# A change to a kernel

A Trainium2 kernel in Tile. Each change is traced through the code before it is run; then its result is given, and at the end why.

## The inputs

From the reference program:

~~~python
D_MODEL = 1024
BATCH = 1
SEQ = 512
DEPTH = 1
HEAD_DIM = 64
N_RWKV_HEADS = 8
RWKV_WIDTH = N_RWKV_HEADS * HEAD_DIM
DECAY_LORA = 64
AAA_LORA = 64
GATE_LORA = 128
GN_EPS = 64e-5
N_Q_HEADS = 8
N_KV_HEADS = 2
Q_PER_KV = N_Q_HEADS // N_KV_HEADS
ATTN_WIDTH = N_Q_HEADS * HEAD_DIM
KV_WIDTH = N_KV_HEADS * HEAD_DIM
WINDOW = 128
BLOCK = 128
RWKV_COLS = 3 * RWKV_WIDTH + DECAY_LORA + AAA_LORA + GATE_LORA
ATTN_COLS = ATTN_WIDTH + 2 * KV_WIDTH
IN_COLS = RWKV_COLS + ATTN_COLS
MIX_WIDTH = RWKV_WIDTH + ATTN_WIDTH
D_FF = 2816
NORM_EPS = 1e-5
kernel_name = 'hymba_rwkv7_swa_sink_macaron'
_first_inputs = setup_inputs
_narrow_inputs = setup_inputs
~~~

The reference program's inputs, by name, type and shape:

~~~text
x: float32 [1, 512, 1024]
norm_ffn1: float32 [1, 1024]
ffn1_gate: float32 [1, 1024, 2816]
ffn1_up: float32 [1, 1024, 2816]
ffn1_down: float32 [1, 2816, 1024]
norm_mix: float32 [1, 1024]
w_in: float32 [1, 1024, 2560]
b_in_attn: float32 [1, 768]
rwkv_shift_mix: float32 [1, 1792]
rwkv_w0: float32 [1, 512]
rwkv_w2: float32 [1, 64, 512]
rwkv_a0: float32 [1, 512]
rwkv_a2: float32 [1, 64, 512]
rwkv_g2: float32 [1, 128, 512]
rwkv_k_k: float32 [1, 512]
rwkv_k_a: float32 [1, 512]
rwkv_r_k: float32 [1, 8, 64]
rwkv_ln_w: float32 [1, 512]
rwkv_ln_b: float32 [1, 512]
attn_sinks: float32 [1, 8]
w_out: float32 [1, 1024, 1024]
norm_ffn2: float32 [1, 1024]
ffn2_gate: float32 [1, 1024, 2816]
ffn2_up: float32 [1, 1024, 2816]
ffn2_down: float32 [1, 2816, 1024]
norm_final: float32 [1024]
~~~

## The kernel

This version passes the check below. Parts that the changes do not touch are left out, as marked.

~~~python
import math
from contextlib import ExitStack
import concourse.bass as bass
import concourse.tile as tile
from concourse import mybir
F32 = mybir.dt.float32
F32R = mybir.dt.float32r
AF = mybir.ActivationFunctionType
ALU = mybir.AluOpType
AX = mybir.AxisListType
P = 128
S = 512
D = 1024
ND = D // P
F = 2816
NF = F // P
C = 64
NC = S // C
# ... lines 19 to 23 left out
LATE = ("wa", "gl", "k0", "r0", "k1")
PE, ACT, DVE = mybir.EngineType.PE, mybir.EngineType.Activation, mybir.EngineType.DVE
POOL, SP = mybir.EngineType.Pool, mybir.EngineType.SP
# ... lines 27 to 36 stand in the diff
         (("pre", 4), "normalize", "norm_mix", (6, 7)),
         (("side", 2), "lora", 0), (("side", 3), "lora", 1), (("side", 4), "lora", 2), (("side", 5), "lora", 3),
         (("side", 13), "bk_nat", 0), (("side", 14), "bk_nat", 1), (("side", 15), "bk_nat", 2), (("side", 16), "bk_nat", 3),
         (("post", 10), "prep_bonus", 0), (("post", 13), "prep_bonus", 1), (("post", 14), "prep_bonus", 2), (("post", 15), "prep_bonus", 3)]
OUTW = 4
MAN1 = {PE, POOL, SP}
STEPS = dict(z="chain_z", zd="evac_z", u="chain_u", uv="evac_uv", ud="evac_ud", s="chain_s", n="state", o="chain_o", oe="evac_o",
             v="values", ve="evac_v", b="below", sc="scores", m="scores_max", w="weigh", we="weigh_end", wa="weigh_act", wd="weigh_dve",
             t="turn", te="evac_t", a="apply", ah="att_high", al="att_low", av="attn_values", vn="evac_vn", bp="bonus", bo="bonus_out",
# ... lines 46 to 51 left out
w.3.0 n.1.1 z.2 w.3.1 gb.2 b.3 te.2 sc.4 we.3 wd.3.1 g.0 zd.2 m.4.0 wa.3.0 u.2 m.4.1 ge.0 t.3 ah.1 uv.2 w.4.0 sc.6 al.1
gb.0 ud.2 s.2 w.4.1 m.6.0 o.2 a.2 n.2.0 oe.2 v.3 ah.2 we.4 te.3 n.2.1 z.3 m.6.1 wa.4.0 b.4 ve.3 al.2 sc.5 wd.4.1 zd.3
w.6.0 u.3 m.5.0 a.3 w.6.1 uv.3 t.4 m.5.1 ah.3 ud.3 s.3 we.6 te.4 al.3 o.3 n.3.0 sc.7 w.5.0 n.3.1 z.4 wa.6.0 m.7.0 b.5
w.5.1 wd.6.1 a.4 m.7.1 zd.4 t.6 oe.3 we.5 ah.4 wd.5.1 w.7.0 u.4 al.4 bp.1 uv.4 te.6 g.1 wd.5.0 w.7.1 bo.1 t.5 ud.4
we.7 s.4 wd.7.0 te.5 o.4 wd.7.1 a.6 oe.4 n.4.0 ge.1 a.5 n.4.1 ah.6 q.1 t.7 al.6 ah.5 b.6 wh.0 gb.1 z.5 al.5 te.7 var.1 ux
wl.0 q.0 a.7 zd.5 var.0 u.5 ah.7 wo.1.0 wh.1 al.7 uv.5 ns.1 s.5 ud.5 wl.1 ht.1 o.5 wo.1.1 n.5.0 oe.5 q.2 n.5.1 z.6 mg.1
b.7 wo.3.0 zd.6 var.2 xa.1 u.6 ns.0 wo.3.1 uv.6 ns.2 ud.6 s.6 xa.3 mh.1 o.6 n.6.0 ht.0 oe.6 ht.2 n.6.1 wo.0.0 mg.2 z.7
mg.0 mh.2 wo.0.1 zd.7 ml.2 mh.0 u.7 ml.1 wh.2 wo.2.0 xa.0 ud.7 wl.2 o.7 wo.2.1 oe.7 ml.0 q.3 wo.5.0 var.3 wh.3 xa.2
wl.3 wo.5.1 wo.4.0 xa.5 ns.3 wo.7.0 ht.3 wo.4.1 mg.3 wo.7.1 wh.4 xa.4 mh.3 wl.4 wo.6.0 ml.3 wo.6.1 xa.7 xa.6
"""
# ... lines 62 to 69 stand in the diff
class Ring:
    def __init__(self, pool, name, n, dt, cols=1024):
        self.t = pool.tile([P, n, cols], dt, tag=name, name=name, bufs=1)
        self.n, self.i = n, 0
    def next(self, c=None):
        t = self.t[:, self.i % self.n]
        self.i += 1
        return t.rearrange("p (k c) -> p k c", c=c) if c else t
class Stream:
    def __init__(self, net, tag, wu, wg, wd):
        self.net, self.nc, self.tag = net, net.nc, tag
        self.pieces, self.raw, self.parts, self.his = [], {}, {}, {}
        self.loaded, self.highs, self.lows = 0, 0, 0
        self.rings = {}
        def add(kind, c, m, idx, nk, n, block):
            p = Piece()
            p.kind, p.c, p.m, p.idx, p.nk, p.n, p.block, p.q = kind, c, m, idx, nk, n, block, len(self.pieces)
            self.pieces.append(p)
        rows = lambda w, r0, nk, c0, n: w[0, r0:r0 + nk * P, c0:c0 + n].rearrange("(k p) c -> p k c", p=P)
        for c in range(6):
            n = min(S, F - c * S)
            nk = 1024 // n
            for m in PRODUCTS:
                for idx in range(4 // nk):
# ... lines 94 to 103 stand in the diff
        return self.rings[k]
    def group(self, pc):
# ... lines 106 to 116 stand in the diff
        self.nc.gpsimd.dma_start(self.raw[pc.kind, pc.c, pc.idx, b], pc.block(i, j), accum_op=ALU.add)
    def add_here(self, pc, b, other):
        a, o = (self.raw[pc.kind, pc.c, pc.idx, x] for x in (b, other))
        self.nc.vector.tensor_tensor(a, a, o, ALU.add)
    def loads(self, upto, by=None):
# ... lines 122 to 138 stand in the diff
            self.his[pc.q] = raw, hi
            self.highs += 1
    def low(self, q):
        while self.lows <= min(q, len(self.pieces) - 1):
            pc = self.pieces[self.lows]
            raw, hi = self.his[pc.q]
            lo = self.ring("lo", LO, F32R).next(pc.n)[:, :pc.nk]
            self.nc.vector.tensor_tensor(lo, raw, hi.bitcast(F32), ALU.subtract)
            self.parts[pc.q] = hi, lo
# ... lines 148 to 157 stand in the diff
        self.low(q)
class Net:
    def __init__(self, ctx, tc, I, out):
        self.tc = tc; self.nc = tc.nc; self.I = I; self.out = out
        pool = lambda **k: ctx.enter_context(tc.tile_pool(**k))
        self.cp = pool(name="const", bufs=1)
        self.sm = pool(name="small", bufs=4)
        self.wp = pool(name="weights", bufs=2)
        self.t8 = pool(name="t8", bufs=1)
        self.t4 = pool(name="t4", bufs=T4)
# ... lines 168 to 172 left out
        self.ds, self.D = {}, {}
        self.dram = pool(name="dram", bufs=1, space=bass.MemoryType.DRAM)
        self.ps = pool(name="ps", bufs=4, space=bass.MemoryType.PSUM)
    def tile2(self, name, shape=(P, S), dt=F32):
        return self.t2.tile(list(shape), dt, tag="t2", name=name)
    def long2(self, name, shape=(P, S), dt=F32):
        return self.l2.tile(list(shape), dt, tag="l2", name=name)
    def tile4(self, name, shape=(P, 2, S), dt=F32):
        return self.t4.tile(list(shape), dt, tag="t4", name=name)
    def extra4(self, tag, name, shape=(P, 2, S), dt=F32):
        return self.x4.tile(list(shape), dt, tag=tag, name=name, bufs=3 if tag == "sc" else 2)
    def tile8(self, name, shape=(P, 4, S), dt=F32):
        return self.t8.tile(list(shape), dt, tag="t8", name=name)
    def psum(self, name, shape=(P, S)):
        return self.ps.tile(list(shape), F32, tag="ps", name=name)
    def psum2(self, name, shape=(P, 2, S)):
        return self.ps.tile(list(shape), F32, tag="ps2", name=name, bufs=2)
    def small(self, name, n, kind=""):
        return self.sm.tile([P, n], F32, tag=f"s{n}{kind}", name=name)
# ... lines 192 to 199 left out
    def consts(self):
        nc, I = self.nc, self.I
        cp = self.cp
        self.pack = cp.tile([P, PACK0], F32, name="pack0")
        self.used = 0
        self.ident = self.const(P)
        nc.gpsimd.memset(self.ident, 1.0)
        nc.gpsimd.affine_select(out=self.ident, in_=self.ident, compare_op=ALU.is_equal, fill=0.0, base=0,
                                pattern=[[-1, P]], channel_multiplier=1)
        self.ones = self.const(1)
        nc.gpsimd.memset(self.ones, 1.0)
        self.mhalf = self.const(32)
        nc.gpsimd.memset(self.mhalf, -0.5)
        raw = cp.tile([ND, P], F32, name="gain1_rows")
        nc.scalar.dma_start(raw, I["norm_ffn1"].rearrange("o (n p) -> (o n) p", p=P))
        self.gain1_rows = raw
    def first_gain(self):
        nc = self.nc
        pt = self.tp("gain1_ps", (P, S))
        nc.tensor.transpose(pt[:, :ND], self.gain1_rows, self.ident[:ND, :ND])
        self.gain1 = self.const(ND)
        nc.vector.tensor_copy(self.gain1, pt[:, :ND])
    def vectors(self):
        nc, I, cp = self.nc, self.I, self.cp
        rows = []
        def add(name, n, src, dst=None):
            rows.append((name, n, src, dst))
# ... lines 227 to 239 left out
        self.col = {}
        r = 0
        for name, k, src, dst in rows:
# ... lines 243 to 246 left out
        pt = self.tp("vec_ps", (P, S))
        nc.tensor.transpose(pt[:, :n], raw, self.ident[:n, :n])
        self.vec = self.const(n)
        nc.vector.tensor_copy(self.vec, pt[:, :n])
    def consts_mix(self):
# ... lines 252 to 286 left out
        nc.gpsimd.dma_start(self.sink, I["attn_sinks"].to_broadcast([P, 8]))
    def v(self, name, j):
        c = self.col[name] + j
        return self.vec[:, c:c + 1]
# ... lines 291 to 331 stand in the diff
        nc.vector.memset(z, 0.0)
        a = self.small("warm_a", 1)
        nc.scalar.activation(a, z[:, 0:1], AF.Copy)
        pt = self.psum("warm_ps")
        for i in range(WARM):
            nc.tensor.matmul(pt, z[:, 0:P], z, start=True, stop=True)
    def split_act(self, name, src, gain):
        nc = self.nc
        t = self.tile4("h_" + name, dt=F32R)
        if gain is None:
            nc.scalar.activation(t[:, 0], src, AF.Copy)
            nc.vector.tensor_tensor(t[:, 1], src, t[:, 0].bitcast(F32), ALU.subtract)
        else:
# ... lines 345 to 356 stand in the diff
        self.nms = self.small("nms", 4, "nms")
        nc.vector.tensor_scalar(self.nms, self.ms, -1.0, None, ALU.mult)
    def stats_spread(self):
        nc = self.nc
        pb = self.psum("rstd_ps")
        for t in range(4):
            nc.tensor.transpose(pb[:, t * P:(t + 1) * P], self.ms[:, t:t + 1].to_broadcast([P, P]), self.ident)
        self.rstd = self.tile2("rstd")
        nc.scalar.activation(self.rstd, pb, AF.Copy)
# ... lines 366 to 370 left out
    def want_high(self, i):
        name, srcs = self.plan.pop(0)
        raw, n = self.weights_load(name, srcs)
        hi, lo = (self.wp.tile([P, 8, P], F32R, tag="o" + x, name=f"{x}_{name}", bufs=OUTW) for x in ("hi", "lo"))
        self.nc.scalar.activation(hi, raw, AF.Copy)
        self.half = name, raw, hi, lo
    def want_low(self, i):
        name, raw, hi, lo = self.half
# ... lines 379 to 383 left out
    def take(self, name):
        if not self.ready:
            self.want()
        got, w = self.ready.pop(0)
        assert got == name, (got, name)
        return w
    def weights(self, name, srcs):
        raw, n = self.weights_load(name, srcs)
        if name.startswith("be"):
            hi, lo = (self.tile4(f"{c}_{name}", (P, 8, P), F32R) for c in ("hi", "lo"))
        else:
            if name[0] == "o":
                hi, lo = (self.wp.tile([P, 8, P], F32R, tag="o" + x, name=f"{x}_{name}", bufs=OUTW) for x in ("hi", "lo"))
            else:
                hi, lo = (self.wsplit.next(P) for x in range(2))
# ... lines 399 to 406 left out
        for dst, src in srcs:
# ... lines 408 to 423 left out
        self.plan = []
        add = lambda name, srcs: self.plan.append((name, srcs))
# ... lines 426 to 434 left out
        for src in range(2):
# ... lines 436 to 440 left out
    def mm3(self, ps, w, k, a, first, last):
        nc = self.nc
        hi, lo = w
        ah, al = a if isinstance(a, list) else (a[:, 0], a[:, 1])
        nc.tensor.matmul(ps, hi[:, k], ah, start=first, stop=False)
        nc.tensor.matmul(ps, hi[:, k], al, start=False, stop=False)
        nc.tensor.matmul(ps, lo[:, k], ah, start=False, stop=last)
    def cols(self, w, c0, n=P):
        return w[0, :, c0:c0 + n].rearrange("(k p) c -> p k c", p=P)
# ... lines 450 to 456 stand in the diff
        return self.ps.tile(list(shape), F32, tag="tp", name=name, bufs=2)
    def operand_turn(self, x, t, h, gain):
        nc = self.nc
        pt = self.tp(f"xt{self.ftag}{t}{h}")
        for j in range(4):
            nc.tensor.transpose(pt[:, j], x[:, h * S + j * P:h * S + (j + 1) * P], self.ident)
        g = gain[:, 4 * h:4 * h + 4].unsqueeze(2).to_broadcast([P, 4, P])
        nc.vector.tensor_tensor(self.xg[t // 2][h][:, :, (t % 2) * P:(t % 2 + 1) * P], pt, g, ALU.mult)
    def operand_sum(self, m, eng=None):
        eng = eng or self.nc.gpsimd
        (a11, a12), (a21, a22) = self.xg
        if m == "M7":
            self.s3 = self.f.tile([P, 4, 256], F32, tag="s3", name=f"s3{self.ftag}", bufs=1)
            eng.tensor_tensor(self.s3, a11, a21, ALU.subtract)
        elif m == "M6":
            eng.tensor_tensor(a21, a22, a21, ALU.subtract)
            eng.tensor_tensor(a11, a11, a21, ALU.add)
        elif m == "M3":
            eng.tensor_tensor(a12, a11, a12, ALU.subtract)
    def operand_split(self, m, t=None):
        (a11, a12), (a21, a22) = self.xg
        src = {"M1": a11, "M7": None, "M2": a12, "M6": a11, "M5": a21, "M3": a12, "M4": a22}[m]
# ... lines 479 to 485 stand in the diff
            src, hi, lo = src[:, :, ts], hi[:, :, ts], lo[:, :, ts]
        self.signed_split(src, hi, lo, m == "M6")
    def signed_split(self, src, hi, lo, negative):
        nc = self.nc
        if negative:
            nc.scalar.activation(hi, src, AF.Copy, scale=-1.0)
            nc.vector.scalar_tensor_tensor(lo, src, -1.0, hi.bitcast(F32), ALU.mult, ALU.subtract)
        else:
            nc.scalar.activation(hi, src, AF.Copy)
            nc.vector.tensor_tensor(lo, src, hi.bitcast(F32), ALU.subtract)
    def acc(self, name):
        return self.ps.tile([P, S], F32, tag="acc", name=name, bufs=6)
    def ffn(self, tag):
        st = self.b if tag == "b" else self.a
        self.due = []
        self.banks = {}
        self.hT = {}
        self.temps = {}
        self.gtr = Ring(self.f, "gt" + tag, 8, F32, S)
        if tag == "a":
            self.xN = self.new_rows()
# ... lines 507 to 513 stand in the diff
            if pc.kind == "gu":
                self.gu_step(st, pc)
            else:
                self.down_step(st, pc)
            while self.due and self.due[0][0] <= q:
                self.due.pop(0)[1]()
    def early(self, tag, st, q):
        for m, (a, b) in OPERANDS.items():
            if q == a:
                self.operand_sum(m)
            if q == b:
# ... lines 525 to 544 stand in the diff
        hi, lo = self.A[m]
        pieces = [p for p in st.group(pc)]
        both = len(pieces) == 1
        for i in (0, 1) if both else (pc.idx,):
            b = self.bank(f"{tag}{c}", m, i)[:, :pc.n]
            ts = slice(i * P, i * P + P)
            first, last = m in ("M1", "M7", "M2"), m in ("M3", "M4", "M2")
            k = 0
            for p in pieces:
                bh, bl = st.parts[p.q]
# ... lines 555 to 559 left out
    def mm3w(self, ps, ah, al, bh, bl, first, last):
        mm = self.nc.tensor.matmul
        mm(ps, ah, bh, start=first, stop=False, skip_group_check=True)
        mm(ps, al, bh, start=False, stop=False, skip_group_check=True)
        mm(ps, ah, bl, start=False, stop=last, skip_group_check=True)
    def bank(self, unit, m, i):
        b = {"M1": "X", "M6": "X", "M5": "X", "M3": "X", "M7": "Q", "M4": "Q", "M2": "Y"}[m]
        if m in ("M1", "M7", "M2"):
            self.banks[b, i] = self.acc(f"{b}{unit}_{i}")
        return self.banks[b, i]
    def gt(self, name):
        return self.gtr.next()
    def gu_post(self, st, pc, m, c, i):
        nc = self.nc
# ... lines 574 to 580 stand in the diff
        if m == "M2":
            nc.vector.tensor_tensor(T["M1", i], Y, T["M1", i], ALU.add)
        if m == "M5":
            g = T["M5", i]
            nc.vector.tensor_tensor(g, Q, g, ALU.add)
            nc.scalar.activation(g, g, AF.Silu, scale=nms[1])
        if m == "M3":
            g = self.gt(f"sg{u}")[:, :n]
            nc.scalar.activation(g, X, AF.Silu, scale=nms[0])
            h = T.pop(("M1", i))
            nc.vector.scalar_tensor_tensor(h, h, ms[0], g, ALU.mult, ALU.mult)
            self.due.append((pc.q + 2, lambda: self.hidden_turn(st, c, i, h, n)))
        if m == "M4":
            h = T.pop(("M6", i))
            nc.vector.tensor_tensor(h, Q, h, ALU.add)
            nc.vector.scalar_tensor_tensor(h, h, ms[1], T.pop(("M5", i)), ALU.mult, ALU.mult)
            self.due.append((pc.q + 2, lambda: self.hidden_turn(st, c, i + 2, h, n)))
    def hidden_turn(self, st, c, t, h, n):
# ... lines 599 to 704 stand in the diff
            self.nf = self.f.tile([P, D], F32, tag="nf", name="nf", bufs=1)
# ... lines 706 to 716 stand in the diff
            self.z[t] = self.f.tile([P, D], F32, tag="z", name=f"z{t}", bufs=4)
        hs = slice(h * S, h * S + S)
        x, ss = self.xN[t][:, hs], self.fs[t]
        nc.scalar.activation(self.f.tile([P, D], F32, tag="sq", name=f"fsq{t}{h}", bufs=1)[:, :S], x, AF.Square, accum_out=ss[:, h:h + 1])
        nc.vector.tensor_tensor(self.z[t][:, hs], x, self.nf[:, hs], ALU.mult)
    def last_row(self, t, h):
        nc = self.nc
        ss, z = self.fs[t], self.z[t]
        o = ss[:, 2:3]
        nc.vector.tensor_scalar(o, ss[:, 1 - h:2 - h], 1.0 / D, 1e-5, ALU.mult, ALU.add)
        nc.vector.scalar_tensor_tensor(o, ss[:, h:h + 1], 1.0 / D, o, ALU.mult, ALU.add)
        nc.gpsimd.tensor_tensor(o, o, self.mhalf[:, 0:1], ALU.pow)
        for k in range(2):
            zh = z[:, k * S:(k + 1) * S]
            if k == 0:
                nc.vector.tensor_scalar(zh, zh, o, None, ALU.mult)
            else:
# ... lines 734 to 742 stand in the diff
            self.nc.gpsimd.dma_start(self.xd[t], self.xN[t])
    def unspill(self):
        self.xN = self.new_rows()
# ... lines 746 to 752 stand in the diff
        for k in range(ND):
            self.mm3(pt, w, k, (self.xh if name in LATE else self.xn)[k], k == 0, k == ND - 1)
        return pt
    def shift(self, name, m, pt, keep=False):
        nc = self.nc
        if name in LATE:
            p = self.tile2("p_" + name)
# ... lines 760 to 763 left out
        nc.scalar.activation(o, p, AF.Copy, scale=self.omix[:, m:m + 1])
        nc.vector.scalar_tensor_tensor(o[:, 1:], p[:, :S - 1], self.v("mix", m), o[:, 1:], ALU.mult, ALU.add)
        return o
    def attn_in(self, name, pt, bias, o=None):
        nc = self.nc
        if o is None:
            o = self.kept() if "a" in KEEP else self.long2("at_" + name)
        nc.scalar.activation(o, pt, AF.Identity, bias=bias)
        return o
    def normalize(self, gain, ms):
        nc = self.nc
# ... lines 775 to 781 stand in the diff
            pt = self.psum(f"{name}{p}")
            cs = slice(p * P, (p + 1) * P)
            nc.tensor.matmul(pt, w[:, cs], x, start=True, stop=False)
            nc.tensor.matmul(pt, self.low[r, cs], x[r], start=False, stop=True)
            return pt
        pw = product("lw", slice(0, 64), self.w2, self.hw)
        s = self.keep("w", f"rate{p}")
        nc.scalar.activation(s, pw, AF.Sigmoid, bias=self.v("rwkv_w0", p))
        pa = product("la", slice(64, 128), self.a2, self.ha)
# ... lines 791 to 796 left out
        self.w2, self.a2, self.low, self.hw, self.ha = (lw(n) for n in ("w2", "a2", "low", "hw", "ha"))
        for i, (hi, src) in enumerate(((self.w2, I["rwkv_w2"][0]), (self.a2, I["rwkv_a2"][0]))):
# ... lines 799 to 805 left out
        self.L, self.Pd, self.Pi, self.rb, self.kk, self.knb, self.kn, self.rn = {}, {}, {}, {}, {}, {}, {}, {}
# ... lines 807 to 846 left out
    def prep(self, p):
# ... lines 848 to 853 left out
        kk = self.tile2(f"kk{p}")
# ... lines 855 to 860 left out
        nc.scalar.activation(a, a, AF.Identity, scale=self.v("rwkv_k_a", p), bias=self.oka[:, p:p + 1])
# ... lines 862 to 902 left out
        A = self.extra4("su", "Arel", (P, 32, 32))
# ... lines 904 to 939 left out
        py = self.psum("py", (P, 16, 32))
# ... lines 941 to 967 left out
        pt = self.bps[p] = self.psum(f"bonus{p}")
        self.bon[p] = self.rT[p]
        nc.tensor.matmul(pt, self.blk, self.bon[p], start=True, stop=True)
# ... lines 971 to 977 left out
        pt = self.gps[p] = self.psum(f"g_ps{p}")
# ... lines 979 to 984 left out
    def mixer(self):
# ... lines 986 to 1012 left out
        self.xn = []
        names = [n for n, _ in RWKV_TILES] + ["ak", "aq0", "aq1", "aq2", "aq3"]
        sol = None
        pt = None
# ... lines 1017 to 1042 left out
        with self.tc.manual_schedule(engines=MAN):
            w = self.take("in_av")
            pt = self.psum("in_ps_av")
            def part(k0, k1):
                for k in range(k0, k1):
                    self.mm3(pt, w, k, self.xn[k], k == 0, k == ND - 1)
# ... lines 1049 to 1078 left out
        return ap.rearrange("t (p r d) -> t p r d", p=4, r=2)
    def values(self, t):
        pv = self.pv[t] = self.psum(f"pv{t}", (P, 4, P))
# ... lines 1082 to 1088 stand in the diff
        V = self.V[c // 2][(c % 2) * 64:(c % 2) * 64 + 64]
        for i in range(2):
            self.nc.sync.dma_start(SU[64:128, i], V)
    def chain_begin(self):
        nc = self.nc
        self.g2 = self.kept() if "a" in KEEP else self.long2("g2")
# ... lines 1095 to 1098 left out
        self.O, self.SU, self.V, self.bps, self.gps, self.aps, self.ops, self.var, self.y = {}, {}, {}, {}, {}, {}, {}, {}, {}
        self.pz, self.pu, self.pS, self.pv, self.g, self.wo, self.wow = {}, {}, {}, {}, {}, {}, {}
        self.mixed = self.pairs("mx")
# ... lines 1102 to 1141 left out
        pc = self.PC[:, c, 4 * g:4 * g + 4].rearrange("k (p r) -> k p r", r=2).unsqueeze(3).to_broadcast([C, 2, 2, C])
# ... lines 1143 to 1155 left out
    def norm_var(self, t):
        nc = self.nc
        sq, var = self.var[t]
# ... lines 1159 to 1164 left out
    def head_turn(self, t):
        O = self.O.pop(t)
        pt = self.ops[t] = self.psum(f"oT{t}", (P, 4, P))
        for p in range(4):
            self.nc.tensor.transpose(pt[:, p], O[:, p * P:(p + 1) * P], self.ident)
    def mix_gate(self, t):
        nc = self.nc
        pt = self.ops.pop(t)
        ts = slice(t * P, (t + 1) * P)
# ... lines 1174 to 1187 left out
    def split_low(self, pairs, i, t, src):
        hi, lo = (x[:, :, t * P:(t + 1) * P] for x in pairs[i])
# ... lines 1190 to 1238 left out
    def scores_max(self, u, half):
# ... lines 1240 to 1242 left out
        for j in range(2 * half, 2 * half + 2):
            nc.vector.tensor_tensor_reduce(out=sc[:, j, :W], in0=pss[:, j, :W], in1=self.wmask[:, 2 * P - W:], op0=ALU.add,
                                           op1=ALU.max, scale=0.125, scalar=self.sink[:, h * 4 + j:h * 4 + j + 1],
                                           accum_out=m[:, j:j + 1])
# ... lines 1247 to 1273 left out
    def turn(self, u):
        nc = self.nc
        sc, W = self.sc[u][:2]
        pp = self.psum2(f"pT{u}", (P, 2, 4, P))
        for kt in range(W // P):
            for j in range(4):
                nc.tensor.transpose(pp[:, kt, j], sc[:, j, kt * P:(kt + 1) * P], self.ident)
        self.pp[u] = [pp[:, kt] for kt in range(W // P)]
    def evac_t(self, u):
        pp = self.pp.pop(u)
        both = self.t4.tile([P, 2, 4, P], F32, tag="PT", name=f"PT{u}", bufs=3)
# ... lines 1285 to 1287 left out
    def apply(self, u):
# ... lines 1289 to 1292 left out
        PT = self.PT.pop(u)
        k = len(PT)
        for kt in range(k):
            V = self.Vn[:, n + 1 - k + kt, h * 64:h * 64 + 64]
# ... lines 1297 to 1302 left out
    def out_product(self, ps, tiles, w, t, k, first, last):
        ah, al = (x[:, k % 2, t * P:(t + 1) * P] for x in tiles[k // 2])
        bh, bl = (x.rearrange("p (k m) c -> p k (m c)", k=2)[:, k % 2] for x in w)
        self.mm3w(ps, ah, al, bh, bl, first, last)
    def out_att(self, m, half):
# ... lines 1308 to 1310 left out
        for k in (2 * half, 2 * half + 1):
            self.out_product(self.wo[m], self.amix, self.wow[2 * h + half], t, k, k == 0, k == 3)
    def out_add(self, m):
        t, h = m % 4, m // 4
        x = self.xN[t][:, h * S:h * S + S]
        self.nc.vector.tensor_tensor(x, self.wo[m], x, ALU.add)
# ... lines 1317 to 1357 stand in the diff
    with ExitStack() as ctx:
        n = Net(ctx, tc, I, out)
        n.make_plan()
        man = lambda: tc.manual_schedule(engines=MAN_F)
        with tc.manual_schedule(engines=MAN1):
# ... lines 1363 to 1369 stand in the diff
                n.ffn("b")
                n.finish()
_INS = ["x", "norm_ffn1", "ffn1_gate", "ffn1_up", "ffn1_down", "norm_mix", "w_in", "b_in_attn", "rwkv_shift_mix",
        "rwkv_w0", "rwkv_w2", "rwkv_a0", "rwkv_a2", "rwkv_g2", "rwkv_k_k", "rwkv_k_a", "rwkv_r_k", "rwkv_ln_w",
        "rwkv_ln_b", "attn_sinks", "w_out", "norm_ffn2", "ffn2_gate", "ffn2_up", "ffn2_down", "norm_final"]
_OUTS = [((1, S, D), "float32")]
def kernel(**inputs):
# ... lines 1377 to 1388 left out
    for i, (shape, dtype) in enumerate(_OUTS):
        dt = _mybir.dt.from_np(_np.dtype(dtype))
        outs.append(nc.dram_tensor(f"out_{i}_dram", shape, dt, kind="ExternalOutput").ap())
# ... lines 1392 to 1396 left out
~~~

## The check

Each version is built for the chip and then run in the instruction-level simulator with its race detector on. The run must end, and the outputs must be finite and agree with the reference within bounds. A version can fail by a data race, a semaphore race, a deadlock, NaN or inf, wrong values, a read of memory that it has not written, or a refusal by the build. The simulator fills memory that was never written with NaN and refuses most reads of bytes that still belong to an earlier tile. Tile gives a tile its slot at its first write; tiles of one tag take their slots in the order in which the code first writes them, while other ready work may be reordered; a deadlock over slots is found when the kernel is built.

## Change 1, to the kernel above

~~~diff
--- before.py
+++ after.py
@@ -27,10 +27,9 @@
 MAN = {PE, ACT, DVE, POOL, SP}
 AHEAD = 2
 MAN_F = {PE, ACT, DVE, POOL, SP}
-PRODUCTS = ("M1", "M7", "M2", "M6", "M5", "M3", "M4")
-LOADS, LOADS_D, HIGH, LOW, HI, LO = 9, 5, 3, 2, 5, 4
-SUMS_AHEAD = 5
-OPERANDS = {"M2": (0, 0), "M6": (1, 2), "M5": (4, 4), "M3": (5, 6), "M4": (8, 8)}
+PRODUCTS = ("M1", "M2", "M7", "M6", "M5", "M3", "M4")
+LOADS, LOADS_D, HIGH, LOW, HI, LO = 9, 7, 3, 2, 5, 4
+OPERANDS = {"M6": (4, 5), "M5": (6, 6), "M3": (6, 7), "M4": (9, 9)}
 SUMS, NORMS, GRAM = (4, 6, 7, 9), (5, 7, 8, 10), (7, 9, 10, 12)
 BUDGET = (3, 3, 3, 3, 3, 3, 9)
 EXTRA = [(("post", 2), "normalize", "norm_mix", (0, 1, 2)), (("post", 3), "normalize", "norm_mix", (3, 4, 5)),
@@ -62,8 +61,8 @@
 RWKV_TILES = [("wa", 12), ("gl", 13), ("k0", 4), ("r0", 0), ("k1", 5), ("r1", 1), ("k2", 6), ("r2", 2), ("k3", 7), ("r3", 3),
               ("v0", 8), ("v1", 9), ("v2", 10), ("v3", 11)]
 HALVES = (slice(0, 64), slice(64, 128))
-KEEP = "rgvaVO"
-PACK0, PACK, HELD = 1024, 1792 + 768, 512 * sum({"r": 4, "v": 4, "g": 1, "e": 1, "O": 4, "V": 1, "w": 8, "k": 4, "a": 3}[x] for x in KEEP)
+KEEP = "rgvaVOe"
+PACK0, PACK, HELD = 2048, 1792 + 768, 512 * sum({"r": 4, "v": 4, "g": 1, "e": 1, "O": 4, "V": 1, "w": 8, "k": 4, "a": 3}[x] for x in KEEP)
 DECAY = math.exp(-0.5)
 class Piece:
     pass
@@ -94,10 +93,9 @@
                     add("gu", c, m, idx, nk, n, lambda i, j, c=c, n=n, nk=nk, idx=idx:
                         rows((wu, wg)[j], i * S + idx * nk * P, nk, c * S, n))
         self.first_down = len(self.pieces)
-        for m in PRODUCTS:
-            for c in range(6):
-                nk = 2 if c < 5 else 1
-                add("d", c, m, c, nk, S, lambda i, j, c=c, nk=nk: rows(wd, c * S + i * nk * P, nk, j * S, S))
+        for h in range(2):
+            for c in range(NF // 2):
+                add("d", c, None, h, 2, S, lambda i, j, c=c, h=h: rows(wd, c * 256, 2, h * S, S))
     def ring(self, k, n, dt):
         if k not in self.rings:
             self.rings[k] = Ring(self.net.f, k + self.tag, n, dt)
@@ -106,11 +104,7 @@
         return [p for p in self.pieces if (p.kind, p.c, p.m) == (pc.kind, pc.c, pc.m)]
     def tile(self, pc, b):
         n = self.net
-        if pc.kind == "gu":
-            t = self.ring("rawa", 6, F32).next(pc.n) if b[0] == "1" else self.ring("rawb", 4, F32).next(pc.n)
-        else:
-            tag = "rawd" if b[0] == "1" else "raws"
-            t = n.f.tile([P, 2, S], F32, tag=tag, name=f"r{b}{self.tag}{pc.q}", bufs=12 if b[0] == "1" else 5)
+        t = (self.ring("rawa", 6, F32) if b[0] in "1d" else self.ring("rawb", 4, F32)).next(pc.n)
         t = self.raw[pc.kind, pc.c, pc.idx, b] = t[:, :pc.nk]
         return t
     def add(self, pc, b, i, j):
@@ -122,17 +116,22 @@
         while self.loaded < min(upto, len(self.pieces)):
             pc = self.pieces[self.loaded]
             self.loaded += 1
-            b = {"M1": "11", "M7": "12", "M2": "21", "M3": "22"}.get(pc.m)
-            if b:
-                eng = self.nc.gpsimd if pc.kind == "d" and pc.m != "M3" else by or self.nc.sync
-                eng.dma_start(self.tile(pc, b), pc.block(int(b[0]) - 1, int(b[1]) - 1))
-            if pc.m == "M7":
+            by = by or self.nc.sync
+            if pc.kind == "d":
+                by.dma_start(self.tile(pc, "d"), pc.block(0, 0))
+                continue
+            early = pc.c == 0 and pc.m == "M7"
+            for b in {"M1": ["11"], "M7": ["12"] + ["22"] * early, "M2": ["21"], "M3": ["22"] * (pc.c > 0)}.get(pc.m, []):
+                by.dma_start(self.tile(pc, b), pc.block(int(b[0]) - 1, int(b[1]) - 1))
+            if pc.m == "M7" and not early:
                 self.add(pc, "12", 1, 1)
     def high(self, q):
         while self.highs <= min(q, len(self.pieces) - 1):
             self.loads(self.highs + 1)
             pc = self.pieces[self.highs]
-            b = {"M1": "11", "M5": "11", "M2": "21", "M3": "22"}.get(pc.m, "12")
+            b = {"M1": "11", "M5": "11", "M2": "21", "M3": "22", None: "d"}.get(pc.m, "12")
+            if pc.m == "M7" and pc.c == 0:
+                self.add_here(pc, "12", "22")
             raw = self.raw[pc.kind, pc.c, pc.idx, b]
             hi = self.ring("hi", HI, F32R).next(pc.n)[:, :pc.nk]
             self.nc.scalar.activation(hi, raw, AF.Copy)
@@ -148,10 +147,8 @@
             if pc.m == "M7":
                 self.add_here(pc, "12", "11")
                 self.add(pc, "11", 0, 1)
-            elif pc.m == "M6" and pc.kind == "gu":
+            elif pc.m == "M6":
                 self.add_here(pc, "12", "21")
-            elif pc.m == "M6":
-                self.add(pc, "12", 1, 0)
             self.lows += 1
     def split(self, q):
         self.high(q)
@@ -291,41 +288,42 @@
     def start(self, x):
         nc = self.nc
         self.warm()
-        xin = [self.f.tile([P, D], F32, tag="xin", name=f"xin{t}", bufs=4) for t in range(4)]
-        def load(t, h):
-            nc.sync.dma_start(xin[t][:, h * S:h * S + S], x[0, t * P:(t + 1) * P, h * S:h * S + S])
+        self.consts()
+        xin = self.xin = self.new_rows()
+        def load(h, *ts):
+            for t in ts:
+                nc.sync.dma_start(xin[t][:, h * S:h * S + S], x[0, t * P:(t + 1) * P, h * S:h * S + S])
         a = self.a = self.stream("a")
-        load(0, 0)
-        load(1, 0)
+        load(0, 0, 1)
         a.loads(2)
-        load(2, 0)
-        load(3, 0)
+        load(1, 0, 1)
         a.loads(4)
-        load(0, 1)
-        load(1, 1)
+        load(0, 2, 3)
         a.loads(6)
-        load(2, 1)
-        load(3, 1)
-        self.consts()
+        load(1, 2, 3)
         self.first_gain()
-        self.ss = self.small("ss_a", 4, "ss")
+        self.ss = self.small("ss_a", 8, "ss")
         self.operands_begin("a")
-        gain = self.gain1
-        for h in range(2):
-            for t in range(4):
-                self.operand_turn(xin[t], t, h, gain)
-                if h == 0 and t < 2:
-                    self.operand_split("M1", t)
-                if h == 0 and t == 1:
-                    a.split(0)
-                    a.split(1)
-            if h == 0:
-                self.operand_sum("M7")
-                self.operand_split("M7")
-                a.split(2)
-        for t in range(4):
-            self.row_squares(xin[t], t)
-        self.row_scales()
+        for t in range(2):
+            self.operand_turn(xin[t], t, 0, self.gain1)
+            self.operand_split("M1", t)
+        a.split(0)
+        a.split(1)
+    def start_step(self, q):
+        if q in (1, 2, 4):
+            h, ts = {1: (1, (0, 1)), 2: (0, (2, 3)), 4: (1, (2, 3))}[q]
+            for t in ts:
+                self.operand_turn(self.xin[t], t, h, self.gain1)
+        if q == 1:
+            self.operand_split("M2")
+        if q == 2:
+            self.operand_sum("M7")
+        if q == 3:
+            self.operand_split("M7")
+        if q in (4, 5, 6, 7):
+            self.row_squares(self.xin[q - 4], q - 4)
+        if q == 7:
+            self.row_scales()
     def warm(self):
         nc = self.nc
         z = self.tile2("warm", (P, S), mybir.dt.bfloat16)
@@ -345,12 +343,16 @@
             nc.scalar.activation(t[:, 0], src, AF.Copy, scale=gain)
             nc.vector.scalar_tensor_tensor(t[:, 1], src, gain, t[:, 0].bitcast(F32), ALU.mult, ALU.subtract)
         return t
-    def row_squares(self, x, t):
-        self.nc.scalar.activation(self.f.tile([P, D], F32, tag="sq", name=f"sq{t}", bufs=1), x, AF.Square,
-                                  accum_out=self.ss[:, t:t + 1])
-    def row_scales(self):
-        nc = self.nc
-        ss = self.ss
+    def row_squares(self, x, t, h=None):
+        hs = slice(0, D) if h is None else slice(h * S, h * S + S)
+        c = t if h is None else 4 * h + t
+        self.nc.scalar.activation(self.f.tile([P, D], F32, tag="sq", name=f"sq{t}{h}", bufs=1)[:, hs], x[:, hs], AF.Square,
+                                  accum_out=self.ss[:, c:c + 1])
+    def row_scales(self, halves=False):
+        nc = self.nc
+        ss = self.ss[:, 0:4]
+        if halves:
+            nc.vector.tensor_tensor(ss, ss, self.ss[:, 4:8], ALU.add)
         nc.vector.tensor_scalar(ss, ss, 1.0 / D, 1e-5, ALU.mult, ALU.add)
         self.ms = self.small("ms", 4, "ms")
         nc.gpsimd.tensor_tensor(self.ms, ss, self.mhalf[:, 0:4], ALU.pow)
@@ -450,7 +452,8 @@
     def stream(self, tag):
         return Stream(self, tag, *(self.I[f"ffn{1 + (tag == 'b')}_{w}"] for w in ("up", "gate", "down")))
     def operands_begin(self, tag):
-        self.xg = [[self.f.tile([P, 4, 256], F32, tag="xg", name=f"xg{tag}{r}{h}", bufs=4) for h in range(2)] for r in range(2)]
+        xg = [self.f.tile([P, 2, 4, 256], F32, tag="xg", name=f"xg{tag}{r}", bufs=2) for r in range(2)]
+        self.xg = [[t[:, h] for h in range(2)] for t in xg]
         self.A = {}
         self.ftag = tag
     def tp(self, name, shape=(P, 4, P)):
@@ -479,7 +482,8 @@
         if m == "M7":
             src = self.s3
         if m not in self.A:
-            self.A[m] = [self.f.tile([P, 4, 256], F32R, tag="ga", name=f"A{self.ftag}{m}{c}", bufs=14) for c in "hl"]
+            both = self.f.tile([P, 2, 4, 256], F32R, tag="ga", name=f"A{self.ftag}{m}", bufs=7)
+            self.A[m] = [both[:, c] for c in range(2)]
         hi, lo = self.A[m]
         if t is not None:
             ts = slice(t * P, t * P + P)
@@ -507,7 +511,7 @@
         n = len(st.pieces)
         for q in range(n):
             pc = st.pieces[q]
-            st.loads(min(q + LOADS, max(q + LOADS_D, st.first_down, 2 * q - st.first_down)))
+            st.loads(max(q + LOADS_D, min(q + LOADS, st.first_down)))
             st.high(q + HIGH)
             st.low(q + LOW)
             self.early(tag, st, q)
@@ -525,20 +529,19 @@
                 self.operand_split(m)
         if tag == "a" and q == 20:
             self.vectors()
-        if tag == "a" and q == len(st.pieces) - 8:
+        if tag == "a" and q == len(st.pieces) - 6:
             self.consts_mix()
-        if q == st.first_down + 3:
+        if tag == "a" and q < 8:
+            self.start_step(q)
+        fd = st.first_down
+        if q == fd + 2:
             if tag == "b":
                 self.xN = self.new_rows()
             for t in range(4):
                 self.nc.gpsimd.dma_start(self.xN[t], self.I["x"][0, t * P:(t + 1) * P] if tag == "a" else self.xd2[t])
-        for k in range(st.first_down, len(st.pieces)):
-            if q == max(k - SUMS_AHEAD, st.first_down - 2):
-                self.down_sums(st.pieces[k])
-        k = q + LOW
-        if st.first_down <= k < len(st.pieces) or q == st.first_down - 1:
-            for k in range(st.first_down, k + 1) if q == st.first_down - 1 else (k,):
-                self.down_split(st.pieces[k])
+        for k in {fd - 3: (0,), fd - 1: (1,)}.get(q, (q - fd + 2,) if q >= fd else ()):
+            if k < NF // 2:
+                self.down_split(k)
     def gu_step(self, st, pc):
         nc = self.nc
         m, c, tag = pc.m, pc.c, st.tag
@@ -574,7 +577,7 @@
         n, T = pc.n, self.temps
         X, Q, Y = (self.banks[b, i][:, :n] if (b, i) in self.banks else None for b in "XQY")
         u = f"{st.tag}{c}_{i}"
-        ms, nms = ([s[:, t:t + 1] for t in (i, i + 2)] for s in (self.ms, self.nms))
+        ms, nms = ([s[:, t:t + 1] for t in (i, i + 2)] for s in (self.ms, self.nms)) if m in ("M5", "M3", "M4") else (None, None)
         if m in ("M1", "M6", "M5"):
             T[m, i] = self.gt(f"s{m}{u}")[:, :n]
             nc.scalar.activation(T[m, i], X, AF.Copy)
@@ -599,106 +602,86 @@
         nc = self.nc
         nf = n // P
         if c not in self.hT:
-            self.hT[c] = self.f.tile([P, nf, S], F32, tag=f"hT{nf}", name=f"hT{st.tag}{c}", bufs=5 if nf == 4 else 1)
+            self.hT[c] = self.f.tile([P, 4, S], F32, tag="hT", name=f"hT{st.tag}{c}", bufs=6)[:, :nf]
         pt = self.tp(f"ht{st.tag}{c}_{t}")[:, :nf]
         for f in range(nf):
             nc.tensor.transpose(pt[:, f], h[:, f * P:(f + 1) * P], self.ident)
         nc.scalar.activation(self.hT[c][:, :, t * P:(t + 1) * P], pt, AF.Copy)
-    def down_blocks(self, c):
-        hT = self.hT[c]
-        k = hT.shape[1] // 2
-        return [[hT[:, a * k:a * k + k, r * 256:r * 256 + 256] for a in range(2)] for r in range(2)]
-    def down_sums(self, pc):
-        if pc.m not in ("M7", "M6", "M3"):
-            return
-        eng = self.nc.gpsimd
-        (a11, a12), (a21, a22) = self.down_blocks(pc.c)
-        if pc.m == "M7":
-            self.ds[pc.c] = self.f.tile([P, 2, 256], F32, tag="ds", name=f"ds{pc.q}", bufs=5)[:, :pc.nk]
-            eng.tensor_tensor(self.ds[pc.c], a11, a21, ALU.subtract)
-        elif pc.m == "M6":
-            eng.tensor_tensor(a21, a22, a21, ALU.subtract)
-            eng.tensor_tensor(a11, a11, a21, ALU.add)
-        elif pc.m == "M3":
-            eng.tensor_tensor(a12, a11, a12, ALU.subtract)
-    def down_split(self, pc):
-        (a11, a12), (a21, a22) = self.down_blocks(pc.c)
-        m = pc.m
-        src = self.ds[pc.c] if m == "M7" else {"M1": a11, "M2": a12, "M6": a11, "M5": a21, "M3": a12, "M4": a22}[m]
-        both = self.f.tile([P, 2, 2, 256], F32R, tag="dd", name=f"dd{pc.q}", bufs=5)
-        hi, lo = (both[:, x, :pc.nk] for x in range(2))
-        self.signed_split(src, hi, lo, m == "M6")
-        self.D[pc.q] = hi, lo
+    def down_split(self, k):
+        src = self.hT[k // 2][:, 2 * (k % 2):2 * (k % 2) + 2]
+        both = self.f.tile([P, 2, 2, S], F32R, tag="dd", name=f"dd{self.ftag}{k}", bufs=NF // 2)
+        self.signed_split(src, both[:, 0], both[:, 1], False)
+        self.D[k] = both
     def down_step(self, st, pc):
-        m, c, tag = pc.m, pc.c, st.tag
-        first, last = m in ("M1", "M7", "M2"), m in ("M3", "M4", "M2")
+        c, h, tag = pc.c, pc.idx, st.tag
+        last = c == NF // 2 - 1
         if c == 0:
-            for i in range(2):
-                self.bank(f"{tag}d", m, i) if first else None
-        if c == 4:
-            return
-        todo = [(p, i) for i in range(2) for p in ((st.pieces[pc.q - 1], pc) if c == 5 else (pc,))]
-        for p, i in todo:
-            b = self.bank_of(m, i)
-            hi, lo = self.D[p.q]
-            bh, bl = st.parts[p.q]
-            ts = slice(i * P, i * P + P)
-            for kk in range(p.nk):
-                self.mm3w(b, hi[:, kk, ts], lo[:, kk, ts], bh[:, kk], bl[:, kk], first and p.c == 0 and kk == 0, last and p.c == 5)
-        if c == 5:
-            for i in range(2):
-                self.down_post(m, i)
-        if m == "M4":
+            self.da = [self.acc(f"d{tag}{h}{t}") for t in range(4)]
+        both = self.D[c]
+        bh, bl = st.parts[pc.q]
+        for t in range(4):
+            ts = slice(t * P, t * P + P)
+            for k in range(2):
+                self.mm3w(self.da[t], both[:, 0, k, ts], both[:, 1, k, ts], bh[:, k], bl[:, k], c == 0 and k == 0, last and k == 1)
+            if last:
+                self.down_post(t, h)
+                if h:
+                    (self.last_a if tag == "a" else self.last_b)(t)
+        if h:
             (self.tail_a if tag == "a" else self.tail_b)(c)
-    def bank_of(self, m, i):
-        return self.banks[{"M7": "Q", "M4": "Q", "M2": "Y"}.get(m, "X"), i]
-    def down_post(self, m, i):
-        for t, h, sign in {"M1": [(i, 0, 1)], "M7": [(i + 2, 1, -1)], "M2": [(i, 0, 1)], "M6": [(i + 2, 0, 1)], "M5": [(i + 2, 1, -1)],
-                           "M3": [(i, 1, -1)], "M4": [(i + 2, 0, 1)]}[m]:
-            x = self.xN[t][:, h * S:h * S + S]
-            self.nc.vector.scalar_tensor_tensor(x, self.bank_of(m, i), 0.5 * sign, x, ALU.mult, ALU.add)
-    def turn_rows(self, j, gain):
-        nc = self.nc
-        pt = self.tp(f"xt_m{j}", (P, S))
-        for t in range(4):
-            nc.tensor.transpose(pt[:, t * P:(t + 1) * P], self.xN[t][:, j * P:(j + 1) * P], self.ident)
-        g = self.v(gain, j)
-        h = self.xh[j] = self.tile4(f"h_an{j}", dt=F32R)
-        nc.scalar.activation(h[:, 0], pt, AF.Copy, scale=g)
-        nc.vector.scalar_tensor_tensor(h[:, 1], pt, g, h[:, 0].bitcast(F32), ALU.mult, ALU.subtract)
-        if j % 2 == 0:
-            self.xTp = self.f.tile([P, 2, S], F32, tag="xT", name=f"xT{j}", bufs=4)
-        self.xT[j] = self.xTp[:, j % 2]
-        nc.scalar.activation(self.xT[j], pt, AF.Copy)
+    def down_post(self, t, h):
+        x = self.xN[t][:, h * S:h * S + S]
+        self.nc.vector.scalar_tensor_tensor(x, self.da[t], 0.5, x, ALU.mult, ALU.add)
+    def turn_block(self, t, h):
+        nc = self.nc
+        if (h, 0) not in self.xparts:
+            self.xparts[h, 0] = self.f.tile([P, 4, S], F32, tag="xm", name=f"xm{h}", bufs=2)
+            for c in (1, 2):
+                self.xparts[h, c] = self.f.tile([P, 4, S], F32R, tag="xmp", name=f"xmp{h}{c}", bufs=4)
+            for j in range(4):
+                self.xh[4 * h + j] = [self.xparts[h, c][:, j] for c in (1, 2)]
+                self.xT[4 * h + j] = self.xparts[h, 0][:, j]
+        pt = self.tp(f"xt_m{t}{h}")
+        for j in range(4):
+            nc.tensor.transpose(pt[:, j], self.xN[t][:, h * S + j * P:h * S + j * P + P], self.ident)
+        g = self.vec[:, self.col["norm_mix"] + 4 * h:self.col["norm_mix"] + 4 * h + 4].unsqueeze(2).to_broadcast([P, 4, P])
+        x, hi, lo = (self.xparts[h, c][:, :, t * P:t * P + P] for c in range(3))
+        nc.vector.tensor_tensor(x, pt, g, ALU.mult)
+        nc.scalar.activation(hi, x, AF.Copy)
+        nc.vector.tensor_tensor(lo, x, hi.bitcast(F32), ALU.subtract)
     def tail_a(self, c):
         if c == 0:
-            self.xh, self.xT = {}, {}
-            self.ss = self.small("ss_m", 4, "ss")
+            self.xh, self.xT, self.xparts = {}, {}, {}
+            self.ss = self.small("ss_m", 8, "ss")
             self.ready, self.ahead = [], AHEAD
-        if c in (1, 2, 3, 5):
-            self.turn_rows({1: 4, 2: 5, 3: 6, 5: 7}[c], "norm_mix")
-        if c in (1, 2):
-            self.row_squares(self.xN[c - 1], c - 1)
+        if 3 <= c <= 6:
+            self.turn_block(c - 3, 0)
+        if 1 <= c <= 4:
+            self.row_squares(self.xN[c - 1], c - 1, 0)
+        if c in (6, 8):
             self.want()
-    def between(self, gain):
+    def last_a(self, t):
+        if t:
+            self.turn_block(t - 1, 1)
+    def between(self):
         self.first_pts = []
         ws = []
         def part(i, ks):
             for k in ks:
-                self.mm3(self.first_pts[i], ws[i], k, self.xh[k], k == 4, k == 3)
+                self.mm3(self.first_pts[i], ws[i], k, self.xh[k], k == 0, k == 7)
         for i in range(2):
             ws.append(self.take("in_" + RWKV_TILES[i][0]))
             self.first_pts.append(self.psum("in_ps_" + RWKV_TILES[i][0]))
-            part(i, range(4, 8))
-        for j in range(4):
-            self.turn_rows(j, gain)
-        for t in (2, 3):
-            self.row_squares(self.xN[t], t)
-        self.row_scales()
-        part(0, range(4))
+            part(i, range(4))
+            if i == 0:
+                self.turn_block(3, 1)
+        for t in range(4):
+            self.row_squares(self.xN[t], t, 1)
+        self.row_scales(True)
+        part(0, range(4, 8))
         self.want()
         self.stats_spread()
-        part(1, range(4))
+        part(1, range(4, 8))
     def tail_b(self, c):
         nc = self.nc
         if c == 0:
@@ -706,11 +689,12 @@
             nc.sync.dma_start(self.nf, self.I["norm_final"].partition_broadcast(P))
             self.z = {}
             self.fs = {t: self.small(f"fs{t}", 4, "fs") for t in range(4)}
-        for t, h, at in ((0, 0, 1), (0, 1, 1), (1, 0, 2), (1, 1, 2), (2, 1, 3), (3, 1, 3)):
-            if c == at:
-                self.last_half(t, h)
-                if t < 2 and h == 1:
-                    self.last_row(t, 1)
+        if 1 <= c <= 4:
+            self.last_half(c - 1, 0)
+    def last_b(self, t):
+        if t:
+            self.last_half(t - 1, 1)
+            self.last_row(t - 1, 1)
     def last_half(self, t, h):
         nc = self.nc
         if t not in self.z:
@@ -734,9 +718,8 @@
                 nc.scalar.activation(zh, zh, AF.Copy, scale=o)
             nc.sync.dma_start(self.out[0, t * P:(t + 1) * P, k * S:(k + 1) * S], zh)
     def finish(self):
-        for t in (2, 3):
-            self.last_half(t, 0)
-            self.last_row(t, 0)
+        self.last_half(3, 1)
+        self.last_row(3, 1)
     def spill(self):
         self.xd = self.dram.tile([4, P, D], F32, name="x_spill")
         for t in range(4):
@@ -746,7 +729,8 @@
         for t in range(4):
             self.nc.gpsimd.dma_start(self.xN[t], self.xd[t])
     def new_rows(self):
-        return [self.f.tile([P, D], F32, tag="xN", name=f"xN{t}", bufs=4) for t in range(4)]
+        pairs = [self.f.tile([P, 2, D], F32, tag="xN", name=f"xN{i}", bufs=2) for i in range(2)]
+        return [pairs[t // 2][:, t % 2] for t in range(4)]
     def proj(self, name):
         w = self.take("in_" + name)
         pt = self.psum("in_ps_" + name)
@@ -775,7 +759,7 @@
         for m in ms:
             xn = self.tile2(f"xnorm{m}")
             nc.vector.tensor_tensor(xn, self.xT[m], self.rstd, ALU.mult)
-            self.xn.append(self.split_act(f"m{m}", xn, self.v(gain, m)))
+            self.xn.append(self.split_act(f"m{m}", xn, None))
     def lora(self, p):
         nc = self.nc
         def product(name, r, w, x):
@@ -1082,7 +1066,9 @@
         for p in range(4):
             self.nc.tensor.matmul(pv[:, p], self.vT[p][:, t * P:(t + 1) * P], self.cent, start=True, stop=True)
     def evac_v(self, t):
-        self.V[t] = self.tile2(f"V{t}")
+        if t % 2 == 0:
+            self.Vp = self.t4.tile([P, 2, S], F32, tag="Vp", name=f"V{t}", bufs=2)
+        self.V[t] = self.Vp[:, t % 2]
         self.nc.scalar.activation(self.V[t], self.pv.pop(t).rearrange("s p d -> s (p d)"), AF.Copy)
     def below(self, c):
         SU = self.SU[c] = self.extra4("su", f"SU{c}")
@@ -1317,41 +1303,42 @@
     def out_mix(self, next_gain):
         st = self.b = self.stream("b")
         self.operands_begin("b")
-        self.ss = self.small("ss_b", 4, "ss")
+        self.ss = self.small("ss_b", 8, "ss")
         self.xd2 = self.dram.tile([4, P, D], F32, name="x2_spill")
         c = self.col[next_gain]
         gain = self.vec[:, c:c + 8]
         def turn(m):
             t, h = m % 4, m // 4
             self.operand_turn(self.xN[t], t, h, gain)
-            if h == 0:
-                if t < 2:
-                    self.operand_split("M1", t)
-                if t == 3:
-                    self.operand_sum("M7", self.nc.vector)
-                    self.operand_split("M7")
-            else:
+            if t < 2:
+                self.operand_split("M2" if h else "M1", t)
+            if h:
                 self.row_squares(self.xN[t], t)
                 self.nc.gpsimd.dma_start(self.xd2[t], self.xN[t])
+            elif t == 3:
+                self.operand_sum("M7", self.nc.vector)
+                self.operand_split("M7")
         w = {}
-        for m in range(8):
+        done = []
+        for n, m in enumerate((0, 1, 4, 5, 2, 3, 6, 7)):
             t, h = m % 4, m // 4
-            if t == 0:
-                for kp in range(2):
-                    w[kp] = self.take(f"o1_{2 * h + kp}")
+            for i in (2 * h, 2 * h + 1):
+                if i not in w:
+                    w[i] = self.take(f"o1_{i}")
             ps = self.wo[m] = self.acc(f"wo1_{m}")
             for k in range(4):
-                self.out_product(ps, self.mixed, w[k // 2], t, k, k == 0, k == 3)
-            if m in (0, 1) and self.plan:
+                self.out_product(ps, self.mixed, w[2 * h + k // 2], t, k, k == 0, k == 3)
+            if n < 2 and self.plan:
                 self.want()
             self.out_add(m)
-            if m < 4:
-                st.loads(2 * m + 2, self.nc.scalar)
-            if m > 0:
-                turn(m - 1)
-            if m >= 5:
-                st.high(m - 5)
-                st.low(m - 5)
+            if n < 3:
+                st.loads(2 * n + 2, self.nc.scalar)
+            if done:
+                turn(done[-1])
+            done.append(m)
+            if n >= 5:
+                st.high(n - 5)
+                st.low(n - 5)
         turn(7)
         self.row_scales()
 def block(tc, I, out):
@@ -1363,7 +1350,7 @@
             with man():
                 n.start(I["x"])
                 n.ffn("a")
-                n.between("norm_mix")
+                n.between()
             n.mixer()
             with man():
                 n.out_mix("norm_ffn2")
~~~

### Trace

1. The diff in order.
- Constants: `PRODUCTS` now runs M1, M2, M7, M6, M5, M3, M4; `OPERANDS` holds M6 (4, 5), M5 (6, 6), M3 (6, 7), M4 (9, 9); `LOADS_D` is 7.
- `KEEP` gains "e"; `PACK0` doubles to 2048 columns.
- Stream: down pieces become 2 x 11 of [P, 2, 512]; raw tiles come from rings `rawa` (6) and `rawb` (4); the first M7 loads "22" and adds it on VectorE.
- `start`: only the h=0 turns of t=0,1 and M1 remain; the rest moves to `start_step(q)`.
- `row_squares`/`row_scales`: eight columns, optional halves.
- `xg` and `ga` become paired tiles, with 2 and 7 slots.
- `early`: calls `start_step` for q < 8; new `down_split` schedule.
- Down product: a plain product into four `acc` banks; `turn_block`, `between`, `tail_a`, `tail_b` and `finish` follow.
- `V` moves to a paired tag in `t4`; `out_mix` takes the tiles in the order 0, 1, 4, 5, 2, 3, 6, 7.

2. Piece numbers in the first column block. For c=0, `n = min(S, F - c * S)` is 512, `nk` is 2 and idx runs over 0, 1. So M1 is q 0,1; M2 is 2,3; M7 is 4,5; M6 is 6,7; M5 is 8,9; M3 is 10,11; M4 is 12,13. Each product needs its split operand `self.A[m]` by its first q.

3. Raw rings under the new order. M1 takes `rawa` 0,1; M2 takes `rawb` 0,1; the early M7 takes "12" in `rawa` 2,3 and "22" in `rawb` 2,3. Is the "22" that M3 reads at q=10 overwritten first? The next `rawb` user is M2 of c=1 at q 16,17, which takes slots 0,1 again. M3 with c=0 loads nothing and finds "22" under the key `("gu", 0, idx, "22")`. M5 reads "11", to which `low` of M7 added block (0, 1) after the VectorE sum. Names and slots agree.

4. PSUM banks in the new order. M1 opens X, M2 opens Y, M7 opens Q, each for i = 0, 1: six `acc` tiles with `bufs=6`. Y is finished at M2 and its sum into `T["M1", i]` follows the X copy at M1. At M5 `Q` exists, since M7 precedes it. The scales `ms` are taken only for M5, M3 and M4; `row_scales` runs at q=7 in `start_step` and M5 first posts at q=8. This closes.

5. Operands of stream "a", q by q. `ffn` does loads, `high`, `low`, then `self.early(tag, st, q)`, then the step.
- Before q=0: `start` turns t=0,1 with h=0, so `a11` is full. `a12`, `a21` and `a22` are unwritten.
- q=1: `start_step` turns h=1, t=0,1 into `a12`, then splits M2. M2 runs at q=2.
- q=2: turns h=0, t=2,3 into `a21`, then `operand_sum("M7")` writes `s3`. The order within the method is correct.
- q=3: splits M7, in time for q=4.

6. The q=4 trip. Is `a22` written before M6's sum reads it? `start_step` at q=4 gives `4: (1, (2, 3))`, so it is the call that writes `self.xg[1][1]`, which is `a22`. The sum is issued by the loop in `early`: `for m, (a, b) in OPERANDS.items(): if q == a: self.operand_sum(m)`, and `OPERANDS["M6"]` is (4, 5). Both fall in the same call of `early`.

7. Order inside `early`. The loop over `OPERANDS` stands first; its last line, `self.operand_split(m)`, is context in the hunk. After it come the `vectors` test, the `consts_mix` test, and only then `if tag == "a" and q < 8: self.start_step(q)`. Thus at q=4 the code issues `eng.tensor_tensor(a21, a22, a21, ALU.subtract)` on GpSimd before the two `operand_turn` calls that fill `a22`.

8. Could another line have filled `a22` already? `operands_begin` only names two tiles of [P, 2, 4, 256] under tag "xg" and slices them. The only writer of `xg` before the sums is `operand_turn`. The calls before q=4 carry (t, h) = (0,0), (1,0), (0,1), (1,1), (2,0), (3,0). None is (2,1) or (3,1). The upper half of the second `xg` tile, 4 x 256 fp32 per partition, is therefore unwritten when it is read.

9. Could reordering put the write first? Dependencies are taken from program order, so the later write by `operand_turn` is a write after that read and must wait for it. The slot already exists, because the q=2 turn wrote `a21`, the other half of the same tile; so the build has no missing slot to stop on. The engines also run under `manual_schedule`. The read precedes the write on every schedule.

10. Consequence. `a21` becomes unwritten bytes minus `a21`, and `a11` takes that sum. At q=5 M6 is split from `a11`, and at q=6 M5 from `a21`; both feed matmuls into X. With NaN fill the damage would reach every later value, but the first event is the read itself. Stream "b" is not affected: there `out_mix` makes all eight turns before `ffn("b")`.

11. Other places, briefly. The split copies use `F32R` outputs on ScalarE and VectorE in SBUF, as `signed_split` already does. In the down product the four tiles `d{tag}{h}{t}` take four of the six `acc` slots; `first` opens each at c=0, k=0 and `last` closes it at c=10, k=1. `down_split` covers k=0 at fd-3, k=1 at fd-1, then k = q-fd+2 from fd on, so 2 to 10 arrive two pieces ahead. `turn_block` keeps h=0 in c 3 to 6, after the h=0 posts. The pool layout in `Net.__init__` is partly left out, so no space total can be formed.

12. Weighing. The space growth from `PACK0` and "e" stays an open, unproven risk. The read of `a22` at q=4, ahead of its only writer, is certain on every schedule and comes near the start of the run. The forecast is a read of never-written memory, with NaN as the form it could otherwise take.

Verdict before the run: it reads memory that it has not written, or goes out of bounds (chance of passing: 4 in 100).

### Result

The version read memory that it had not written, or went out of bounds.

~~~text
RuntimeError: Attempt to read data for sbuf tensor xga1_138 (id: 16) accessed memory that's uninitialized
~~~

## Trying a fix

Steps 6 to 8 found this fault. The message's `xga1` is the `xg` tile with tag "a" and r=1, whose upper half is `a22`; the suffix 138 and id 16 are allocation labels. The turns must precede the sum, so `start_step` moves ahead of the `OPERANDS` loop.

~~~diff
--- before.py
+++ after.py
@@ -523,4 +523,6 @@
                 self.due.pop(0)[1]()
     def early(self, tag, st, q):
+        if tag == "a" and q < 8:
+            self.start_step(q)
         for m, (a, b) in OPERANDS.items():
             if q == a:
@@ -532,6 +534,4 @@
         if tag == "a" and q == len(st.pieces) - 6:
             self.consts_mix()
-        if tag == "a" and q < 8:
-            self.start_step(q)
         fd = st.first_down
         if q == fd + 2:
~~~

At q=4 both turns now fill `a22` before M6's subtraction. M2, M7, M6, M5, M3 and M4 are split at q=1, 3, 5, 6, 7 and 9, each before its product at 2, 4, 6, 8, 10 and 12. No tile or byte is added. The remaining risk is a later fault that the early stop hid, in the new down product, `turn_block` or left-out code, so the balance favours a pass without certainty. Chance of passing: 80 in 100.

The patched version passed the check.

The pass confirms that the early read is gone and that no later fault trips the check; the patched version was not run on a chip. The patch cures the fault and gives up no part of the change. At q=5 to 7 it also puts the row squares ahead of the splits, which the cure does not need. The reading of 138 and id 16 as allocation labels rests on no printed line.

## Why change 1 failed

The rule comes from the check: a tile region must be written before a `tensor_tensor` such as M6's reads it. Tile takes dependencies from program order, so a writer that stands after its reader cannot supply the bytes. Before the change the loop over `OPERANDS` was safe, because `start` made all eight turns before `ffn("a")`.

On a chip (inferred, not run) M6 and M5 would use whatever bytes were there, giving wrong results.

The trace in hindsight. The forecast was right. Steps 6, 7 and 8 decided it and hold: the q=4 trip, the call order inside `early`, and the list of six earlier turns. The doubt in step 12 about space, from `PACK0` and the "e" in `KEEP`, is settled: the failing version built, and the patched version keeps both and passed. The trace named no second certain fault, and the run showed none. Step 12 rested its doubt on the left-out lines of `Net.__init__`, as step 11 said.

To carry over. When set-up writes are moved from before a loop into a per-step function, compare, for each step number, the place of that call with every reader in the same step, and list which tile regions the earlier calls have written.
